# A change to a kernel

A Trainium2 kernel in raw Bass. Each change is traced through the code before it is run; then its result is given, and at the end why.

## The inputs

From the reference program:

~~~python
D_MODEL = 1024
BATCH = 1
SEQ = 512
DEPTH = 2
EPS_RMS = 1e-6
EPS_LN = 1e-5
W_CONV = D_MODEL
CONV_K = 31
W_POOL = D_MODEL
POOL_WINDOWS = (2, 4, 8, 16)
POOL_GROUPS = len(POOL_WINDOWS)
POOL_GW = W_POOL // POOL_GROUPS
W_EVEN_IN = 3 * W_CONV + 2 * W_POOL
W_EVEN_MIX = W_CONV + W_POOL
LRU_HEADS = 12
LRU_HD = 128
W_LRU = LRU_HEADS * LRU_HD
LRU_CONV_K = 4
LRU_C = 8.0
N_EVEN = (DEPTH + 1) // 2
N_ODD = DEPTH // 2
N_A_LAYERS = DEPTH // 2
N_B_LAYERS = DEPTH - N_A_LAYERS
SSM_GROUP = 16
SSM_GROUPS = D_MODEL // SSM_GROUP
SSM_STATE = 64
SSM_CHUNK = 128
DT_MIN = 1e-3
DT_MAX = 1e-1
HEAD_DIM = 64
N_HEADS = D_MODEL // HEAD_DIM
N_KV_HEADS = N_HEADS // 4
GQA_GROUP = N_HEADS // N_KV_HEADS
WINDOW = 128
ATTN_BLOCK = 128
ROPE_THETA = 500000.0
ROT_DIM = HEAD_DIM // 4
D_FF = 4 * D_MODEL
PLE_DIM = 256
RMS_EPS = 1e-6
NEG_INF = -1e30
_drawn_inputs = setup_inputs
def setup_inputs(seed=0):
    out = dict(first_inputs(seed))
    for name, value in second_inputs(seed + 1).items():
        if name != "x":
            out[name + "_2"] = value
    return out
def setup_inputs(seed=0):
    import zlib
    import numpy as np
    out = dict(_drawn_inputs(seed))
    spreads = {}
    factors = {'norm_even': 4.147,
     'conv_a_b': 8.0,
     'ln_a_g': 8.0,
     'ln_a_b': 8.0,
     'pool_b': 8.0,
     'norm_odd': 6.184,
     'b_rg': 8.0,
     'b_ig': 8.0,
     'norm_mix_2': 6.611,
     'ssm_lambda_re_2': 64.0,
     'ssm_log_dt_2': 2.714,
     'ssm_b_re_2': 3.684,
     'ssm_b_im_2': 3.704,
     'ssm_c_re_2': 3.753,
     'ssm_c_im_2': 3.718,
     'kv_norm_2': 8.0,
     'attn_sinks_2': 24.665,
     'norm_ple_2': 8.0,
     'norm_final_2': 7.99}
    for name, (base, spread) in spreads.items():
        noise = np.random.default_rng([zlib.crc32(name.encode()), seed]).standard_normal(out[name].shape)
        drawn = base * np.exp(spread * noise) if base else spread * noise
        out[name] = __import__('jax').numpy.asarray(drawn.astype(out[name].dtype))
    for name, factor in factors.items():
        out[name] = (out[name] * factor).astype(out[name].dtype)
    return out
~~~

## The kernel

This version passes the check below. Parts that the changes do not touch are left out, as marked.

~~~python
import itertools
import math
from collections import deque
from contextlib import ExitStack
import numpy as np
import concourse.bass as bass
from concourse import mybir
F32 = mybir.dt.float32
F32R = mybir.dt.float32r
ALU = mybir.AluOpType
ACT = mybir.ActivationFunctionType
AX = mybir.AxisListType
T = 512
PI = math.pi
TWO_PI_HI = 6.28125
TWO_PI_MID = float(np.float32(2 * PI - 6.28125))
TWO_PI_LO = float(np.float32(2 * PI - 6.28125 - TWO_PI_MID))
ROUND = 12582912.0
VECS = [
    ("norm_even", 8), ("conv_a_w", 31 * 8), ("conv_a_b", 8), ("ln_a_g", 8), ("ln_a_b", 8),
    ("pool_b", 8), ("pool_scale", 8), ("norm_odd", 8), ("conv_c_w", 4 * 12), ("conv_c_b", 12),
    ("b_rg", 12), ("b_ig", 12), ("lru_lambda", 12), ("final_norm", 8), ("norm_mix", 16),
    ("ssm_d", 8), ("kv_norm", 8), ("norm_mlp", 16), ("norm_ple", 16), ("norm_final", 8),
    ("sinks", 16),
]
VCOL = {}
_at = 0
for _n, _c in VECS:
# ... lines 29 to 35 stand in the diff
SP = {"lre": 0, "lim": 32, "ldt": 64}
NSP = 96
EVEN = ("G0 A0 G1 A1 B0 B1 B2 B3 G2 A2 G3 A3 S0 S1 S2 S3 P0 B4 B5 G4 A4 G5 A5 B6 S4 B7 S5 S6 S7 "
        "G6 A6 G7 A7 P1 F0 F1 F2 F3 F4 F5 F6 F7 K0 K1 K2 K3 K4 K5 K6 K7 O0 O1 O2 O3 O4 O5 O6 O7").split()
ODD = ("X0 X1 X2 X3 X4 R0 X5 X6 X7 X8 X9 X10 X11 R1 G0 G1 G2 G3 G4 G5 R2 G6 G7 G8 G9 G10 G11 "
       "O0 O1 O2 O3 O4 O5 O6 O7 Q0 Q1 Q2 Q3").split()
EVEN = [(x[0], int(x[1:])) for x in EVEN]
ODD = [(x[0], int(x[1:])) for x in ODD]
EVEN_UNIT = {
    "G": lambda c: ("in_even", 0, 8 + c), "A": lambda c: ("in_even", 0, c), "B": lambda c: ("in_even", 0, 24 + c),
    "F": lambda c: ("in_even", 0, 16 + c), "S": lambda c: ("in_even", 0, 32 + c), "P": lambda h: ("pool", 0, h),
    "K": lambda n: ("out_even", 1, n), "O": lambda n: ("out_even", 0, n),
}
ODD_UNIT = {
    "X": lambda h: ("in_odd", 0, h), "R": lambda g: ("rgig", 0, g), "G": lambda h: ("in_odd", 0, 12 + h),
    "O": lambda n: ("out_odd", 0, n), "Q": lambda n: ("out_odd4", 0, n),
}
MLP = [("up", 0), ("up", 1), ("down", 0), ("up", 2), ("down", 1), ("up", 3), ("down", 2), ("down", 3)]
def mlp_units(l):
    return [(f"up{l}", 0, 8 * q + c) if p == "up" else (f"down{l}", q, c) for p, q in MLP for c in range(8)]
CONV_AT = [4, 14, 24, 34]
TAPS = 6
PARAMETERS = 12
PX_AT = {c: c for c in range(8)}
FILL = {0: (24, 0), **{n: (4, 8) for n in range(11, 17)}, 17: (0, 14)}
FILLED = {0: ("wq", 0, 4), 2: ("wq", 0, 5), 4: ("wq", 0, 6), 6: ("wq", 0, 7), 8: ("proj1", 0, 0), 10: ("proj1", 0, 1),
          12: ("woa", 0, 0), 14: ("woa", 0, 1), 16: ("woa", 0, 2)}
ROT_AT = {0: 3, 1: 4, 3: 5, 5: 6, 7: 7}
PJ_END = {6: (0,), 7: (1, 2), 8: (3, 4), 9: (5, 6), 10: (7,)}
def att_units():
    out = [("wk", 0, 0), ("wk", 0, 1), ("wv", 0, 0), ("wv", 0, 1)] + [("wq", 0, n) for n in range(8)]
# ... lines 67 to 71 left out
IDX = {what: i for i, what in enumerate(ORDER)}
# ... lines 73 to 84 left out
    def inc(self, name, key, by=1):
        s = self.sem(name)
        self.count[name] += by
        assert (name, key) not in self.value, (name, key)
        self.value[name, key] = self.count[name]
        return s, by
    def at(self, name, key):
        s = self.sem(name)
        assert self.known is None or (name, key) in self.known, (name, key)
        return s, self.known[name, key] if self.known else 1
class Banks:
    def __init__(self, aps):
        self.queue, self.bank = deque((ap, None) for ap in aps), {}
    def take(self, key, freed_by):
        ap, before = self.queue.popleft()
        self.queue.append((ap, freed_by if isinstance(freed_by, tuple) else (freed_by, key)))
        self.bank[key] = ap
        return ap, before
    def add(self, ap, before):
        self.queue.append((ap, before))
def program(nc, ctx, known, D):
    m = Signals(nc, ctx, known)
    inc, at = m.inc, m.at
# ... lines 108 to 110 left out
    RAW = sb("RAW", [128, NR, 1024])
    sb("pad0", [128, 16])
    WH = sb("WH", [128, NS, 1024], F32R)
    WL = sb("WL", [128, NS, 1024], F32R)
    VE = sb("VE", [128, NV])
    CO = sb("CO", [128, NCC])
    MEAN = sb("MEAN", [128, 128])
    NT = 9
    TMP = sb("TMP", [128, NT, 576])
    RS = sb("RS", [128, 2, T])
    SM = sb("SM", [128, 16])
    SP4 = sb("SP4", [128, 2, 12])
    SM2 = sb("SM2", [128, 25])
    G12 = sb("G12", [128, 8])
    MG = sb("MG", [128, 8, 2])
    sb("pad1", [128, 48])
    sub = ExitStack()
    COS, SIN = sb("COS", [128, 8, 4, 128], F32, sub), sb("SIN", [128, 8, 4, 128], F32, sub)
    sub.close()
    P0h, P0l = sb("P0h", [128, 8, T], F32R), sb("P0l", [128, 8, T], F32R)
    ACC = sb("ACC", [128, T])
    SPA = sb("SPA", [128, NSP])
    PW = sb("PW", [128, 2, 5, 32])
    SW = sb("SW", [128, 12, 32])
    FT = sb("FT", [128, 2, 32])
    psum = [ctx.enter_context(nc.psum_tensor(f"B{i}", [128, 512], F32)) for i in range(8)]
# ... lines 137 to 143 stand in the diff
    scope = ExitStack()
    sub = ExitStack()
    E1hf, E1lf, E2hf, E2lf = (sb(n, [128, 8, T], F32, sub) for n in ("E1hf", "E1lf", "E2hf", "E2lf"))
    sub.close()
    E1h, E1l = sb("E1h", [128, 8, T], F32R, scope), sb("E1l", [128, 8, T], F32R, scope)
    E2h, E2l = sb("E2h", [128, 8, T], F32R, scope), sb("E2l", [128, 8, T], F32R, scope)
    UP = sb("UP", [128, 8, 30 + T], F32, scope)
    LS = sb("LS", [128, T], F32, scope)
    AG = sb("AG", [128, 8, T], F32, scope)
    scope.close()
    ssm_tables = ExitStack()
    SPT = sb("SPT", [128, NSC], F32, ssm_tables)
    BB = sb("BB", [128, 2, 32, 16], F32, ssm_tables)
    sb("pad3", [128, 32], F32, ssm_tables)
    scope = ExitStack()
    Yh, Yl = sb("Yh", [128, 12, T], F32R, scope), sb("Yl", [128, 12, T], F32R, scope)
    XP = sb("XP", [128, 2, 3 + T], F32, scope)
    XC = [sb("XC", [128, 7, T], F32, scope)]
    GT = sb("GT", [128, 4, T], F32, scope)
    IX = sb("IX", [128, 8, T], F32, scope)
    scope.close()
    scope = ExitStack()
    CA = sb("CA", [128, 3, 2, 4, 5, 32], F32, scope)
    sb("gap0", [128, 256], F32, scope)
    U4 = sb("U4", [128, 4, 4, 128], F32, scope)
    BX = sb("BX", [128, 2, 32, 32], F32, scope)
# ... lines 170 to 183 left out
    RO = sb("RO", [128, 2, T], F32, scope)
# ... lines 185 to 192 left out
    RP = sb("RP", [128, 4, T], F32, sub)
# ... lines 194 to 237 left out
    def linear(pe, what, xh, xl, chunks, freed_by, ready=None, between={}, first=False):
        i = IDX[what]
        wh, wl = weights(i)
        b, before = banks.take(what, freed_by)
        if before:
            pe.wait_ge(*at(*before))
        pe.wait_ge(*at("w_hi" if first or not ready else "w_lo", i))
        chunks = list(chunks)
        ws = {c: slice(n * 128, n * 128 + 128) for n, c in enumerate(chunks)}
        def product(w, x, c, start=False, stop=False):
            return pe.matmul(b[:, :], w[:, ws[c]], x[:, c, :], start=start, stop=stop)
        for n, c in enumerate(chunks):
            if ready:
                pe.wait_ge(*at("x_hi", (ready, c)))
            product(wh, xh, c, start=n == 0)
            if first:
                pe.matmul(CB[0][:, 0:128], MEAN[:, :], MEAN[:, :], start=True, stop=True)
                if n:
                    pe.wait_ge(*at("x_lo", (ready, chunks[n - 1])))
                    product(wh, xl, chunks[n - 1])
            elif ready:
                product(wl, xh, c)
            else:
                product(wh, xl, c)
            if n in between:
                between[n]()
        if first:
            pe.wait_ge(*at("x_lo", (ready, chunks[-1])))
            product(wh, xl, chunks[-1])
        if first or not ready:
            pe.wait_ge(*at("w_lo", i))
        for c in chunks:
            if ready and not first:
                pe.wait_ge(*at("x_lo", (ready, c)))
                last = product(wh, xl, c, stop=c == chunks[-1])
            else:
                last = product(wl, xh, c, stop=c == chunks[-1])
        last.then_inc(*inc("unit", what))
# ... lines 276 to 299 left out
    def stat_sums(pe, k, fast=False, pool=banks):
        b, before = pool.take(("sums", k), "stat_ms")
# ... lines 302 to 307 left out
        for j in range(4):
            for i, x in enumerate(sums):
# ... lines 310 to 319 left out
    def stat_spread(pe, k, pool=banks):
        b, before = pool.take(("spread", k), "ln_n" if k == "ln" else "rs")
# ... lines 322 to 324 left out
        for j in range(4):
            last = pe.transpose(b[:, j * 128:j * 128 + 128], SM[:, 8 + j:9 + j].to_broadcast([128, 128]), ident)
        last.then_inc(*inc("stat_spread", k))
    NORMS = ["even", "ln", "odd", "final", "mix", "mlp0", "ple0", "att", "mlp1", "ple1", "out"]
    def rs(k):
        return RS[:, NORMS.index(k) % 2, :]
# ... lines 331 to 345 left out
    def add_to_h(dve, what, n, key, before=None):
# ... lines 347 to 352 left out
    def sp_start(sp):
# ... lines 354 to 360 left out
        sp.dma_start(CO[:, :], D["consts"]).then_inc(*inc("ld_consts", 0, 16))
# ... lines 362 to 365 left out
    def pe_even(pe):
# ... lines 367 to 369 left out
        for n, (kind, c) in enumerate(EVEN):
            what = even_what(n)
            if kind in "GABFS":
                linear(pe, what, P0h, P0l, range(8), "evac_d", "even" if n == 0 else None,
                       {2: {5: lambda: stat_sums(pe, "even", True)}, 3: {5: lambda: spread_even(pe)}}.get(n, {}), n == 0)
            elif kind == "P":
# ... lines 376 to 378 left out
                for g in range(2):
                    for j in range(2):
                        o = 4 * c + 2 * g + j
                        b, before = banks.take(("yb", o), "evac_d")
# ... lines 383 to 392 left out
            elif kind == "K":
                linear(pe, what, E1h, E1l, range(8), "h", "yb" if c == 0 else None,
                       {2: {4: lambda: ln_mean(pe)},
                        4: {1: lambda: stat_sums(pe, "ln", True), 7: lambda: stat_spread(pe, "ln")}}.get(c, {}))
            else:
                linear(pe, what, E2h, E2l, range(8), "h", "ya" if c == 0 else None)
    def ln_mean(pe):
        b, before = banks.take("mean", "ln_sub")
# ... lines 401 to 406 left out
    def act_even(act):
# ... lines 408 to 410 left out
        for c in range(8):
            act.wait_ge(*at(f"ld_h{c}", c))
            split_hi(act, "even", c, P0h[:, c, :], H[:, c, :], vec("norm_even", c))
# ... lines 414 to 428 left out
        for n in range(len(EVEN) + 3):
# ... lines 430 to 438 left out
            if n + 1 in CONV_AT:
                conv_first(act, CONV_AT.index(n + 1))
    def conv_first(act, p):
        for c in (2 * p, 2 * p + 1):
            act.wait_ge(*at("evac_d", ("in_even", 0, c)))
# ... lines 444 to 448 left out
    def act_even_follow(act, n, s):
        kind, c = EVEN[n]
        what = even_what(n)
        if kind == "G" and s == 0:
            act.wait_ge(*at("evac_d", what))
# ... lines 454 to 457 left out
        elif kind == "S" and s == 0:
            act.wait_ge(*at("evac_d", what))
            act.activation(E1hf[:, c, :], E1hf[:, c, :], ACT.Silu).then_inc(*inc("b_silu", c))
        elif kind == "P" and s == 1:
            for o in range(4 * c, 4 * c + 4):
                act.wait_ge(*at("evac_d", ("yb", o)))
                split_hi(act, "yb", o, E1h[:, o, :], E1lf[:, o, :], vec("pool_scale", o))
        elif kind == "F" and s == 0:
            act.wait_ge(*at("evac_d", what))
# ... lines 467 to 469 left out
        elif kind == "O" and s == 0:
            norm_in_act(act, "odd", c, [("odd", P0h, vec("norm_odd", c))], what)
# ... lines 472 to 477 left out
    def act_ln(act, n):
        for i in range(9):
# ... lines 480 to 488 left out
            if i in (1, 3, 6):
                highs(act, n + 4 + (1, 3, 6).index(i))
    def norm_in_act(act, k, c, outs, h_key, fast=False):
        act.wait_ge(*at("h", h_key))
        for key, dst, g in outs:
# ... lines 494 to 503 left out
    def dve_even(dve):
# ... lines 505 to 510 left out
        for c in range(8):
            split_lo_scaled(dve, "even", c, P0l[:, c, :], H[:, c, :], vec("norm_even", c), P0h[:, c, :])
# ... lines 513 to 534 left out
    def dve_even_follow(dve, n, s, parameters):
        kind, c = EVEN[n]
        what = even_what(n)
        if kind == "G" and s == 0:
            if c > 1:
                dve.wait_ge(*at("evac_d", ("in_even", 0, c - 2)))
            scaled(dve, tmp(2 + c % 2), what, "even").then_inc(*inc("evac_d", what))
        elif kind == "A" and s == 0:
            dve.wait_ge(*at("unit", what))
            dve.wait_ge(*at("glu_sig", c))
            dve.tensor_tensor(chunk(c), banks.bank[what][:, :], tmp(2 + c % 2), ALU.mult).then_inc(*inc("evac_d", what))
        elif kind == "B" and s == 0:
# ... lines 547 to 550 left out
            scaled(dve, TMP[:, 4 + c % 2, 16:16 + T], what, "even").then_inc(*inc("evac_d", what))
# ... lines 552 to 556 left out
        elif kind == "S" and s == 0:
            scaled(dve, E1hf[:, c, :], what, "even").then_inc(*inc("evac_d", what))
        elif kind == "P" and s == 0:
            for o in range(4 * c, 4 * c + 4):
                dve.wait_ge(*at("unit", what if o % 4 == 3 else ("yb", o)))
                dve.wait_ge(*at("b_silu", o))
                dve.scalar_tensor_tensor(E1lf[:, o, :], banks.bank["yb", o][:, :], vec("pool_b", o), E1hf[:, o, :],
                                         ALU.add, ALU.mult).then_inc(*inc("evac_d", ("yb", o)))
# ... lines 565 to 567 left out
        elif kind == "F" and s == 0:
            scaled(dve, AG[:, c, :], what, "even").then_inc(*inc("evac_d", what))
# ... lines 570 to 605 left out
        elif kind == "O" and s == 1:
            split_lo_scaled(dve, "odd", c, P0l[:, c, :], H[:, c, :], vec("norm_odd", c), P0h[:, c, :])
    def what_k(n):
        return ("out_even", 1, n)
    def pool_even(pool):
# ... lines 611 to 618 left out
        for n in range(len(EVEN) + 3):
# ... lines 620 to 630 left out
            if n in CONV_AT[1:]:
                conv_sums(pool, CONV_AT.index(n) - 1)
# ... lines 633 to 639 left out
    def pool_even_follow(pool, n, s):
# ... lines 641 to 649 left out
        elif kind == "B" and s == 0:
            g = c // 2
            src = 4 + c % 2
            pool.wait_ge(*at("evac_d", what))
# ... lines 654 to 667 left out
            pool.tensor_tensor(f, f, CO[:, CC["cnt"] + 16 * g:CC["cnt"] + 16 * g + 16], ALU.mult).then_inc(*inc("win", c))
# ... lines 669 to 677 left out
    rbanks.bank = banks.bank
    def pe_odd(pe):
        for _ in range(2):
            rbanks.queue.append(banks.queue.popleft())
        for n, (kind, c) in enumerate(ODD):
# ... lines 683 to 685 left out
            if kind in "XG":
                linear(pe, what, P0h, P0l, range(8), ("x_lo", ("xc" if kind == "X" else "y", c)), "odd" if n == 0 else None)
            elif kind == "O":
                if c == 0:
                    banks.queue.extend(rbanks.queue)
                linear(pe, what, Yh, Yl, range(8), "h", "y" if c == 0 else None)
            elif kind == "R":
                pe.wait_ge(*at("w_lo", i))
                for h in range(4 * c, 4 * c + 4):
                    pe.wait_ge(*at("x_lo", ("xc", h)))
                    for j, r in enumerate("ri"):
                        b, before = rbanks.take((r, h), "evac_a")
# ... lines 698 to 701 left out
            else:
# ... lines 703 to 708 left out
                for j in range(2):
                    b, before = banks.take(("q4", 2 * c + j), "h")
# ... lines 711 to 959 left out
    def act_params(act, part):
# ... lines 961 to 968 left out
        else:
            which = {2: 3, 3: 4}[part]
            act.wait_ge(*at("par", ("angle", which)))
            act.activation(sw(which), sw(5 + which), ACT.Sin).then_inc(*inc("par_a", ("sin", which)))
    def dve_params(dve):
# ... lines 974 to 988 left out
        def cmul(o, x, y, t):
            for i, (p, q) in enumerate(((0, 0), (1, 1), (0, 1), (1, 0))):
# ... lines 991 to 1031 left out
        dve.wait_ge(*at("par_a", ("sin", 4)))
# ... lines 1033 to 1066 left out
        tt(sw(4), sw(4), sw(0), ALU.mult, name="coef")
# ... lines 1068 to 1085 left out
    def dve_turns(dve, q):
        x, y, z = SIN[:, q, :, :], COS[:, q, :, :], four(CB[1][:, :])
        if q == 0:
# ... lines 1089 to 1091 left out
            dve.wait_ge(*at("iota", 0))
# ... lines 1093 to 1101 left out
    def act_iota(act):
        act.wait_ge(*at("scan", 10))
        act.activation(CB[0][:, 0:128], CO[:, CC["iota"]:CC["iota"] + 128], ACT.Copy).then_inc(*inc("iota", 0))
    def act_turns(act, q):
        x, y = SIN[:, q, :, :], COS[:, q, :, :]
        act.wait_ge(*at("turns", (q, 2)))
        act.activation(y, x, ACT.Abs).then_inc(*inc("cos", (q, 0)))
        act.wait_ge(*at("cos", (q, 0)))
        act.activation(y, y, ACT.Sin, bias=SM2[:, 24:25], scale=-2 * PI).then_inc(*inc("cos", (q, 1)))
        act.activation(x, x, ACT.Sin, scale=-2 * PI).then_inc(*inc("sin", q))
    def dve_direct(dve):
        di = SPT[0:32, SC["d4"]:SC["d4"] + 32].unsqueeze(2).to_broadcast([32, 32, 32])
        dve.wait_ge(*at("lru_r", 11))
        dve.tensor_tensor(DI, di, ident[0:32, 0:32].unsqueeze(1).to_broadcast([32, 32, 32]), ALU.mult).then_inc(
# ... lines 1116 to 1157 left out
    def in_products(pool, q):
        powers, other = table_parts("px", q)
        job_free(pool, "px", q)
        for i, (x, y) in enumerate(((0, 0), (1, 1), (0, 1), (1, 0))):
# ... lines 1162 to 1201 left out
    def pe_square_sums(pe, chunks):
        for c in chunks:
            if c == 0:
                _, before = banks.take(("sums", "final"), "stat_ms")
# ... lines 1206 to 1212 left out
    def pe_norms(pe):
        b, before = banks.take(("spread", "mix"), "ssm_mix")
        pe.wait_ge(*at(*before))
        pe.wait_ge(*at("stat_root", "final"))
        for j in range(4):
            last = pe.transpose(b[:, j * 128:j * 128 + 128], SM2[:, 20 + j:21 + j].to_broadcast([128, 128]), ident)
        last.then_inc(*inc("stat_spread", "mix"))
        b, before = banks.take(("spread", "final"), "rs")
        pe.wait_ge(*at(*before))
        for j in range(4):
            last = pe.transpose(b[:, j * 128:j * 128 + 128], SM2[:, 16 + j:17 + j].to_broadcast([128, 128]), ident)
# ... lines 1224 to 1304 left out
    def pe_transposes(pe, q):
        pe.wait_ge(*at("px", q))
        for r in range(2):
            b, before = banks.take(("mt", q, r), "mt")
            pe.wait_ge(*at(*before))
            for g in range(4):
                last = pe.transpose(b[:, g * 128:g * 128 + 128], PX[:, q, r, g, :], ident)
# ... lines 1312 to 1319 left out
    def pe_toeplitz(pe, q):
        z = q % 3
        b, before = banks.take(("tt", q), "tt_copy")
# ... lines 1323 to 1347 left out
    def pe_v(pe, q):
        for r in range(2):
            b, before = vbanks.take(("v", q, r), "state")
# ... lines 1351 to 1370 left out
    def dve_turn_in(dve, q):
# ... lines 1372 to 1377 left out
        dve.wait_ge(*at("sin", q))
# ... lines 1379 to 1414 left out
    def pe_y(pe, q):
        z = q % 3
        b, before = ybanks.take(("y", q), "gelu")
# ... lines 1418 to 1431 left out
    def act_g(act, q):
        act.wait_ge(*at(f"g_in{q % 2}", q))
        split_hi(act, "g", q, P0h[:, q, :], GB[:, 1, q % 2, :])
    def g_lo(eng, q):
        eng.wait_ge(*at("x_hi", ("g", q)))
        eng.tensor_tensor(P0l[:, q, :], GB[:, 1, q % 2, :], P0h[:, q, :].bitcast(F32), ALU.subtract).then_inc(
# ... lines 1438 to 1440 left out
    vbanks.bank = ybanks.bank = banks.bank
    def pe_ssm(pe):
# ... lines 1443 to 1448 left out
        b, before = banks.take("u0", "u4_d")
# ... lines 1450 to 1530 left out
    def pe_glu_start(pe, chunks):
        for what in GLU[:3]:
            i = IDX[what]
            wh, wl = weights(i)
            if chunks[0] == 0:
                _, before = banks.take(what, "evac_a" if what[2] > 7 else "evac_d")
# ... lines 1537 to 1539 left out
            for c in chunks:
                pe.wait_ge(*at("g_lo7" if c == 7 else "g_lo", ("g", c)))
                ws = slice(128 * c, 128 * c + 128)
                last = mm3(pe, b[:, :], wh[:, ws], wl[:, ws], P0h[:, c, :], P0l[:, c, :], c == 0, c == 7)
            if chunks[-1] == 7:
                last.then_inc(*inc("unit", what))
    def pe_glu(pe):
        pe_glu_start(pe, range(7, 8))
        for what in GLU[3:]:
            linear(pe, what, P0h, P0l, range(8), "evac_a" if what[2] > 7 else "evac_d")
# ... lines 1550 to 1561 left out
    def dve_glu(dve):
        for n in range(9):
            if n < 8:
# ... lines 1565 to 1573 left out
                dve.tensor_tensor(s, s, banks.bank[value][:, :], ALU.mult).then_inc(*inc("evac_d", value))
                dve.wait_ge(*at("evac_d", value))
# ... lines 1576 to 1599 left out
    def pe_proj(pe, l, h, pool=banks):
# ... lines 1601 to 1604 left out
        for n in range(4):
            c = 4 * h + n
            b, before = pool.take(("pj", l, c), "evac_a")
# ... lines 1608 to 1625 left out
    def mlp_split(l, q):
        if l == 0:
            return (P2h, P2l) if q % 2 else (P0h, P0l)
        return (R2h, R2l) if q % 2 else (P1h, P1l)
    def mlp_norm(l):
        return (P0h, P0l) if l else (P1h, P1l)
    def mlp_tmp(q, c):
        return tmp(2 + c % 4)
    def pe_mlp(pe, l):
        k = f"mlp{l}"
        for part, q in MLP:
            for c in range(8):
                what = (f"{part}{l}", 0, 8 * q + c) if part == "up" else (f"down{l}", q, c)
                if part == "up":
                    linear(pe, what, *mlp_norm(l), range(8), "evac_d", k if (q, c) == (0, 0) else None)
                else:
                    linear(pe, what, *mlp_split(l, q), range(8), "h", (f"hidden{l}", q) if c == 0 else None)
# ... lines 1643 to 1661 left out
    def act_hidden(act, l, q, c):
        s = mlp_tmp(q, c)
        act.wait_ge(*at("evac_d", (f"up{l}", 0, 8 * q + c)))
        act.activation(mlp_split(l, q)[0][:, c, :], s, ACT.Square)
        act.activation(s, s, ACT.Square).then_inc(*inc("x_hi", ((f"hidden{l}", q), c)))
    def dve_hidden(dve, l, q, c):
# ... lines 1668 to 1670 left out
        dve.scalar_tensor_tensor(mlp_tmp(q, c), banks.bank[what][:, :], 0.0, rs(f"mlp{l}"), ALU.max,
                                 ALU.mult).then_inc(*inc("evac_d", what))
# ... lines 1673 to 1705 left out
    def pe_ple(pe, l):
        for n in range(8):
            linear(pe, (f"gate{l}", 0, n), *mlp_norm(l), range(8), ("h", ("ple", l, n)), f"ple{l}" if n == 0 else None)
# ... lines 1709 to 1712 left out
    def ple_outs(n):
        return [("kv", P2h, vec("kv_norm", n)), ("att", P0h, vec("norm_mix", 8 + n))]
# ... lines 1715 to 1749 left out
    def act_last_halves(act):
        b = tmp(2)
        for t in range(2):
            act.wait_ge(*at("evac_d", ("last", t)))
# ... lines 1754 to 1763 left out
    def dve_last_halves(dve):
# ... lines 1765 to 1767 left out
        for t in range(2):
            dve.tensor_tensor(b[:, half(t)], x[:, half(t)], rs("ple1")[:, half(t)], ALU.mult).then_inc(*inc("evac_d", ("last", t)))
# ... lines 1770 to 1777 left out
    def act_ple_gate(act, l, n):
        act.wait_ge(*at("evac_d", (f"gate{l}", 0, n)))
# ... lines 1780 to 1790 left out
    def dve_q_in(dve, chunks):
        for c in chunks:
            split_lo_scaled(dve, "att", c, P0l[:, c, :], H[:, c, :], vec("norm_mix", 8 + c), P0h[:, c, :])
    def dve_ple(dve):
        stat_mean(dve, "ple0")
        for c in range(8):
            if c != 1:
                scaled(dve, ple_bank(0, c), ("gate0", 0, c), "ple0").then_inc(*inc("evac_d", ("gate0", 0, c)))
            if c == 0:
                scaled(dve, ple_bank(0, 1), ("gate0", 0, 1), "ple0").then_inc(*inc("evac_d", ("gate0", 0, 1)))
# ... lines 1801 to 1808 left out
    def dve_last_ple(dve):
        stat_mean(dve, "ple1")
        for c in range(8):
            if c == 7:
                dve_last_halves(dve)
                continue
            if c != 1:
                scaled(dve, ple_bank(1, c), ("gate1", 0, c), "ple1").then_inc(*inc("evac_d", ("gate1", 0, c)))
            if c == 0:
                scaled(dve, ple_bank(1, 1), ("gate1", 0, 1), "ple1").then_inc(*inc("evac_d", ("gate1", 0, 1)))
            dve_ple_sum(dve, 1, c)
    def pool_ple(pool, l):
        for n in range(9):
            if n < 8:
                lows(pool, IDX[(f"gate{l}", 0, n)] + 4)
                if n == 0:
                    stat_root(pool, f"ple{l}")
            if l == 0 and n < 8:
                add_square(pool, "att", n)
            elif l and n < 7:
                add_square(pool, "out", n)
    def rope_bufs(key):
        kind, n = key
        if kind == "k":
            return tmp(2 * n), tmp(2 * n + 1)
        return RP[:, 2 * (n % 2), :], RP[:, 2 * (n % 2) + 1, :]
    def rope_what(key):
        return ("wk" if key[0] == "k" else "wq", 0, key[1])
    def rope_out(key):
        return KT[:, key[1], :] if key[0] == "k" else Q[:, key[1], :]
    def dve_rope_in(dve, key):
        what = rope_what(key)
        if key[0] == "q" and key[1] < 2:
            dve.wait_ge(*at("unit", ("wv", 0, 1)))
# ... lines 1843 to 1867 stand in the diff
        wh, wl = weights(IDX[what])
        pe.wait_ge(*at("w_lo", IDX[what]))
        for tb in range(4):
            if hf == 0:
                _, before = banks.take(("v", tb), "evac_a")
                pe.wait_ge(*at(*before))
            o = banks.bank["v", tb][:, 0:256]
            for kc in range(4):
                c = 4 * hf + kc
                ts, ws = slice(128 * tb, 128 * tb + 128), slice(256 * kc, 256 * kc + 256)
                pe.matmul(o, P2h[:, c, ts], wh[:, ws], start=c == 0, stop=False)
                pe.matmul(o, P2h[:, c, ts], wl[:, ws], start=False, stop=False)
                last = pe.matmul(o, P2l[:, c, ts], wh[:, ws], start=False, stop=c == 7)
            if tb == 3:
                last.then_inc(*inc("unit", what))
            elif hf:
                last.then_inc(*inc("unit", ("v", tb)))
    def act_values(act):
        act.wait_ge(*at("v_root", 0))
        for tb in range(4):
            act.wait_ge(*at("unit", ("v", tb) if tb < 3 else ("wv", 0, 1)))
            act.activation(V[:, tb, :], banks.bank["v", tb][:, 0:256], ACT.Copy,
                           scale=RK[:, tb:tb + 1]).then_inc(*inc("evac_a", ("v", tb)))
    def place(n):
        a, hp, blk = n // 8, n // 4 % 2, n % 4
        return a, 4 * a + 2 * hp, blk, (128 if blk == 0 else 0), (128 if blk == 0 else 256)
    HALF = [slice(0, 64), slice(64, 128)]
    def pe_scores(pe, n):
# ... lines 1896 to 1898 left out
        for hf in range(2):
            b, before = banks.take(("s", n, hf), "att_s")
# ... lines 1901 to 1903 left out
        for j in range(2):
            for hf, p_ in enumerate(HALF):
# ... lines 1906 to 1916 left out
    def dve_scores(dve, n, hp):
# ... lines 1918 to 1923 left out
        mv = mask[:, k0:256].unsqueeze(1).to_broadcast([128, 2, nk])
# ... lines 1925 to 1960 left out
    def pe_weights(pe, n):
        for hf in halves(n):
            b, before = banks.take(("wt", n, hf), "evac_a")
            pe.wait_ge(*at(*before))
            for h in range(4):
# ... lines 1966 to 1968 left out
                last = pe.transpose(b[:, 128 * h:128 * h + 128], s_head(n, h)[:, o:o + 128], ident)
# ... lines 1970 to 1976 left out
    def pe_out(pe, n):
        a, c0, blk, k0, nk = place(n)
        b, before = banks.take(("o", n), "x_lo")
        pe.wait_ge(*at(*before))
        if n == 0:
            pe.wait_ge(*at("evac_a", ("v", 3)))
        for i, kh in enumerate(halves(n)):
            pe.wait_ge(*at("evac_a", ("wt", n, kh)))
            for hf, p_ in enumerate(HALF):
                kv = 2 * a + hf
                last = pe.matmul(b[p_, 0:256], V[:, blk - 1 + kh, 64 * kv:64 * kv + 64],
                                 wt_buf(n, kh)[:, 256 * hf:256 * hf + 256], start=i == 0, stop=i == len(halves(n)) - 1)
        last.then_inc(*inc("unit", ("o", n)))
    def out_parts(n):
        a, c0, blk, k0, nk = place(n)
        cs, ts = slice(c0, c0 + 2), slice(128 * blk, 128 * blk + 128)
        return P1h[:, cs, ts], P1l[:, cs, ts], banks.bank["o", n][:, 0:256].rearrange("p (c t) -> p c t", c=2)
    def act_out(act, n):
        hi, lo, bv = out_parts(n)
        act.wait_ge(*at("unit", ("o", n)))
        split_hi(act, "o", n, hi, bv)
    def dve_out(dve, n):
        hi, lo, bv = out_parts(n)
        split_lo(dve, "o", n, lo, bv, hi)
    def pe_att(pe):
        linear(pe, ("wk", 0, 0), P2h, P2l, range(8), "evac_d", "kv")
        stat_sums(pe, "att")
# ... lines 2004 to 2017 stand in the diff
        def fill(n, after):
            for _ in range(FILL.get(n, (4, 9))[after]):
                next(products)
        pe_scores(pe, 0)
        for n in range(18):
            if n < 15:
                pe_scores(pe, n + 1)
            if n > 1:
                pe_out(pe, n - 2)
            fill(n, 0)
# ... lines 2028 to 2035 stand in the diff
                pass
    fbanks = Banks([])
    fbanks.bank = banks.bank
    def pe_fill(pe):
        for n in (4, 5, 6, 7):
            yield from pe_queries(pe, n)
        for h in range(2):
            yield from pe_proj(pe, 1, h, fbanks)
        for j in range(4):
            yield from pe_wo(pe, "woa", j, fbanks)
    def pe_queries(pe, n):
        what = ("wq", 0, n)
        wh, wl = weights(IDX[what])
        b, before = fbanks.take(what, "evac_d")
        pe.wait_ge(*at(*before))
        pe.wait_ge(*at("w_hi", IDX[what]))
        for c in range(8):
            ws = slice(128 * c, 128 * c + 128)
            pe.matmul(b[:, :], wh[:, ws], P0h[:, c, :], start=c == 0, stop=False)
            yield
            pe.matmul(b[:, :], wh[:, ws], P0l[:, c, :], start=False, stop=False)
            yield
        pe.wait_ge(*at("w_lo", IDX[what]))
        for c in range(8):
            last = pe.matmul(b[:, :], wl[:, 128 * c:128 * c + 128], P0h[:, c, :], start=False, stop=c == 7)
            if c == 7:
# ... lines 2062 to 2067 left out
    def pe_wo(pe, part, j, pool):
# ... lines 2069 to 2074 left out
        for m in range(2):
            n = 2 * j + m
            b, before = pool.take((part, n), ("h", wo_sum(part, n)))
# ... lines 2078 to 2093 left out
    def act_att(act):
        highs(act, IDX[("wk", 0, 0)] + 4)
        highs(act, IDX[("wk", 0, 1)] + 4)
        stat_copy(act, "att")
        highs(act, IDX[("wv", 0, 1)] + 4)
        act_values(act)
        highs(act, IDX[("wq", 0, 3)] + 4)
        for n in range(18):
            act_proj(act, 1, PJ_END.get(n - 1, ()))
            if n - 1 in FILLED:
                highs(act, IDX[FILLED[n - 1]] + 4)
            if n < 16:
                act_exp(act, n)
            if 1 < n:
                act_out(act, n - 2)
            if 0 < n < 17:
                act_weights(act, n - 1)
            if n == 3:
                act_p(act, 1)
        highs(act, IDX[("woa", 0, 3)] + 4)
        for n in range(8):
            norm_in_act(act, "mlp1", n, [("mlp1", P0h, vec("norm_mlp", 8 + n))], ("wo", 0, n))
            if n % 2 == 0:
                highs(act, IDX[("wob", 0, n // 2)] + 4)
    def dve_att(dve):
        dve_q_in(dve, (3, 4))
        stat_mean(dve, "att")
        dve_q_in(dve, (5, 6))
        dve.wait_ge(*at("stat_root", "att"))
        dve.tensor_copy(RK[:, :], SM[:, 8:12]).then_inc(*inc("v_root", 0))
        dve_q_in(dve, [7])
# ... lines 2125 to 2138 stand in the diff
            if n < 16:
                dve_scores(dve, n, 0)
                dve_scores(dve, n, 1)
# ... lines 2142 to 2148 stand in the diff
            if 0 < n < 17:
                dve_sum(dve, n - 1)
            if n < 16:
                dve_maxima(dve, n)
            if n in ROT_AT and n:
                dve_rope_in(dve, ("q", ROT_AT[n]))
            if n == 4:
                dve_p(dve, 1)
        dve_out(dve, 15)
        dve_wo(dve, "woa", 6)
        dve_wo(dve, "woa", 7)
        for n in range(9):
            if n < 8:
                dve_wo(dve, "wob", n)
            if n > 0:
                split_lo_scaled(dve, "mlp1", n - 1, P0l[:, n - 1, :], H[:, n - 1, :], vec("norm_mlp", 7 + n),
                                P0h[:, n - 1, :])
    def pool_att(pool):
# ... lines 2167 to 2183 stand in the diff
        for n in range(8):
            add_square(pool, "mlp1", n)
            if n in (0, 2, 4, 7):
                lows(pool, IDX[("wob", 0, n // 2)] + 4)
    OUT = {}
    def out_bank(j, half):
        return OUT["out", j, half]
    def pe_turn(pe, c, j):
        pe.wait_ge(*(at("weighted", (7, j // 2)) if c == 7 else at("weighted", c)))
        if ("out", j, c // 4) not in OUT:
            OUT["out", j, c // 4], before = banks.take(("out", j, c // 4), "out")
            pe.wait_ge(*at(*before))
        x = 128 * (c % 4)
        last = pe.transpose(out_bank(j, c // 4)[:, x:x + 128], PJ[:, c, 128 * j:128 * j + 128], ident)
        if c % 4 == 3:
            last.then_inc(*inc("turned", (j, c // 4)))
    def pe_end(pe):
        assert len(banks.queue) == 8
        for t in range(2):
            _, before = banks.take(("sums", ("out", t)), "stat_ms")
            pe.wait_ge(*at(*before))
        def sums(x, t, last=False):
            b = banks.bank["sums", ("out", t)]
            for j in range(2):
                p = pe.matmul(b[:, j:j + 1], x[:, 256 * t + j * 128:256 * t + j * 128 + 128], MEAN[:, 0:1],
                              start=not last and j == 0, stop=last and j == 1)
# ... lines 2210 to 2291 left out
        pool_ssm(pool)
        pool_glu(pool)
        lows(pool, IDX[("proj0", 0, 1)] + 4)
        pool_mlp(pool, 0)
        pool_ple(pool, 0)
        pool_att(pool)
        pool_mlp(pool, 1)
        pool_ple(pool, 1)
        pool_end(pool)
    def sync(sp):
        sp_start(sp)
        for i in range(NR, len(ORDER)):
            if i not in range(GLU0 + 3, GLU0 + 6):
                fetch(sp, i)
            if i == IDX[("out_even", 1, 7)] + 6:
                sp.wait_ge(*at("unit", ("out_even", 1, 7)))
                sp.dma_start(SPT[:, :], D["ssm"]).then_inc(*inc("ld_ssm", 0, 16))
            elif i in (IDX[("out_odd", 0, 0)] + 5, IDX[("out_odd", 0, 0)] + 6):
                for d in range(2):
                    sp_px_zero(sp, 2 * (i - IDX[("out_odd", 0, 0)] - 5) + d)
            elif i == GLU0 + 1:
                sp_zeros(sp)
            elif i == GLU0 + 2:
                sp_ssm(sp)
            elif i == GLU0 + 5:
                sp.wait_ge(*at("ca", 7))
                for kc in range(2):
# ... lines 2319 to 2325 stand in the diff
        for j in range(4):
            sp.wait_ge(*at("out_a", j))
            sp.wait_ge(*at("out_d", j))
            sp.dma_start(D["out"][j], Q[:, 2 * j:2 * j + 2, :]).then_inc(*inc("st_out", j, 16))
        sp.wait_ge(*at("st_out", 3))
    with nc.Block() as block:
        block.tensor(tensor)
        block.scalar(scalar)
        block.vector(vector)
        block.gpsimd(gpsimd)
        block.sync(sync)
    return m.value
def matrices(x):
    heads = [(0, 4), (1, 5), (2, 6), (3, 7), (8, 12), (9, 13), (10, 14), (11, 15)]
    cols = np.concatenate([np.arange(64) + 64 * h for pair in heads for h in pair])
    rg = np.concatenate([x["w_rg"][0], x["w_ig"][0]])
    return {
        "in_even": x["w_in_even"][0], "out_even": x["w_out_even"][0], "pool": x["pool_w"][0],
        "in_odd": x["w_in_odd"][0], "out_odd": x["w_out_odd"][0], "rgig": rg,
        "glu": x["ssm_w_glu_2"][0], "up0": x["w_up_2"][0], "down0": x["w_down_2"][0],
        "up1": x["w_up_2"][1], "down1": x["w_down_2"][1], "gate0": x["w_ple_gate_2"][0],
        "gate1": x["w_ple_gate_2"][1], "proj0": x["w_ple_proj_2"][0], "proj1": x["w_ple_proj_2"][1],
        "wk": x["w_k_2"], "wv": x["w_v_2"], "wq": x["w_q_2"][0][:, cols], "wo": x["w_o_2"][0][cols, :],
    }
def unit_tiles(what):
    name, a, b = what
    if name == "pool":
# ... lines 2353 to 2364 left out
def pack(order, mats):
    out = np.empty((len(order), 128, 8, 128), np.float32)
    for i, what in enumerate(order):
# ... lines 2368 to 2377 left out
                out[i, :, 2 * h + 1, :] = m[12 + 4 * b + h]
        else:
            for j, (r, c) in enumerate(unit_tiles(what)):
                out[i, :, j, :] = m[r * 128:r * 128 + 128, c * 128:c * 128 + 128]
    return out.reshape(len(order), 128, 1024)
def vectors(x):
    cols = []
    def add(v, n):
        cols.append(np.asarray(v).reshape(n, 128).T)
    add(x["norm_even"][0], 8)
    cols.append(x["conv_a_w"][0].reshape(31, 8, 128).transpose(2, 1, 0).reshape(128, 248))
    for n in ("conv_a_b", "ln_a_g", "ln_a_b", "pool_b", "pool_scale", "norm_odd"):
        add(x[n][0], 8)
    cols.append(x["conv_c_w"][0].reshape(4, 12, 128).transpose(2, 1, 0).reshape(128, 48))
    for n in ("conv_c_b", "b_rg", "b_ig", "lru_lambda"):
        add(x[n][0], 12)
    add(x["final_norm"], 8)
    add(x["norm_mix_2"], 16)
    add(x["ssm_d_2"][0], 8)
    add(x["kv_norm_2"], 8)
    add(x["norm_mlp_2"], 16)
    add(x["norm_ple_2"], 16)
    add(x["norm_final_2"], 8)
    heads = [8 * a + 4 * hf + 2 * hp + j for a in range(2) for hp in range(2) for hf in range(2) for j in range(2)]
    cols.append(np.repeat(x["attn_sinks_2"][0][heads][None, :], 128, axis=0))
    return np.ascontiguousarray(np.concatenate(cols, axis=1))
# ... lines 2404 to 2413 stand in the diff
    c[:, CC["mask"]:CC["mask"] + 256] = np.where(ok, 0.0, -1e30)
    for g in range(4):
        w = 2 << g
        c[:, CC["cnt"] + 16 * g:CC["cnt"] + 16 * g + 16] = w / np.minimum(np.arange(1, 17), w)
    c[:, CC["iota"]:CC["iota"] + 128] = np.arange(128)
    return c
def rope_tables():
    inv = np.float32(500000.0) ** (-np.arange(0, 16, 2, dtype=np.float32) / np.float32(16))
    ang = np.arange(T, dtype=np.float32)[None, :] * inv[:, None].astype(np.float32)
    r = np.zeros((128, 2, T), np.float32)
# ... lines 2424 to 2430 stand in the diff
        return a.reshape(32, 2, 64).transpose(1, 2, 0).reshape(128, 32)
    ldt = np.repeat(x["ssm_log_dt_2"][0][:, None], 64, axis=1)
    b = [x[n][0].reshape(32, 2, 64, 16).transpose(1, 2, 0, 3).reshape(128, 512) for n in ("ssm_b_re_2", "ssm_b_im_2")]
    c = [x[n][0].reshape(32, 2, 16, 64).transpose(1, 3, 0, 2).reshape(128, 512) for n in ("ssm_c_re_2", "ssm_c_im_2")]
    small = [gn(x["ssm_lambda_re_2"][0]), gn(x["ssm_lambda_im_2"][0]), gn(ldt)]
    large = b + c + [np.tile(x["ssm_d_2"][0].reshape(32, 32).T, (4, 1))]
    return [np.ascontiguousarray(np.concatenate(p, axis=1)) for p in (small, large)]
def build(nc, known, arrays):
    D = {n: nc.dram_tensor(f"in_{n}", a, F32, kind="ExternalInput").ap() for n, a in arrays.items()}
    for n in "ug":
        D[n] = nc.dram_tensor(n, (8, 128, 4, 128), F32, kind="Internal").ap()
    D["out"] = nc.dram_tensor("out_0", (4, 128, 2, T), F32, kind="ExternalOutput").ap()
    with ExitStack() as ctx:
        return program(nc, ctx, known, D)
def layout(x):
    t = lambda a: np.ascontiguousarray(a)
    small, large = ssm_parameters(x)
    return {
        "w": pack(ORDER, matrices(x)),
        "xT": t(x["x"][0].T.reshape(8, 128, T)),
        "pT": t(x["p_2"][:, 0].transpose(0, 2, 1).reshape(2, 2, 128, T).transpose(0, 2, 1, 3)),
        "vecs": vectors(x),
        "consts": constants(),
        "rope": rope_tables(),
        "ssm": large, "ssm_small": small, "zeros": np.zeros((128, 3840), np.float32),
    }
SHAPES = {"w": (len(ORDER), 128, 1024), "xT": (8, 128, T), "pT": (2, 128, 2, T), "vecs": (128, NV), "consts": (128, NCC),
          "rope": (128, 2, T), "ssm": (128, NSC), "ssm_small": (128, NSP),
          "zeros": (128, 3840)}
def kernel(**inputs):
# ... lines 2461 to 2463 left out
    arrays = layout({n: np.asarray(a) for n, a in inputs.items()})
# ... lines 2465 to 2468 left out
~~~

## The check

Each version is built for the chip and then run in the instruction-level simulator with its race detector on. The run must end, and the outputs must be finite and agree with the reference within bounds. A version can fail by a data race, a semaphore race, a deadlock, NaN or inf, wrong values, a read of memory that it has not written, or a refusal by the build. The simulator fills memory that was never written with NaN and refuses most reads of bytes that still belong to an earlier tile. The race detector takes semaphore waits and drains, with what follows from them, as order. Queue order serves between TensorE's matmuls and transposes, except in the row-tile case below; on another engine it does not order a compute instruction's write after an earlier compute instruction's read, whatever the distance. It also counts as data races, when nothing orders them, two engines on one PSUM bank and 32-partition quadrant, reads included; two matmuls from different row tiles of one tiling mode into one bank and quadrant; and two Pool instructions in which different Q7 cores both read or both write the same 16 partitions, the cores being counted from each operand's start partition. A wait on an engine's compute instruction covers its earlier compute instructions. Most reads of SBUF or PSUM bytes last written under another tensor's name are refused, padding included.

## Change 1, to the kernel above

~~~diff
--- before.py
+++ after.py
@@ -29,7 +29,7 @@
     VCOL[_n] = _at
     _at += _c
 NV = _at
-CC = {"ident": 0, "rot": 128, "mask": 256, "cnt": 512, "iota": 576}
+CC = {"ident": 0, "mask": 128, "cnt": 384, "iota": 448}
 NCC = 704
 SC = {"br": 0, "bi": 512, "cr": 1024, "ci": 1536, "d4": 2048}
 NSC = 2080
@@ -137,7 +137,6 @@
     banks = Banks(psum[:6])
     CB = psum[6:]
     ident = CO[:, 0:128]
-    rot = CO[:, CC["rot"]:CC["rot"] + 128]
     mask = CO[:, CC["mask"]:CC["mask"] + 256]
     sink = VE[:, VCOL["sinks"]:VCOL["sinks"] + 16]
     sb("pad2", [128, 32])
@@ -1843,25 +1842,21 @@
         elif key[0] == "q":
             dve.wait_ge(*at("rope", ("q", key[1] - 2)))
         scaled(dve, rope_bufs(key)[0], what, "att").then_inc(*inc("evac_d", what))
-    def pe_rope(pe, key):
-        b, before = banks.take(("rot", key), "rope_m")
-        pe.wait_ge(*at(*before))
-        pe.wait_ge(*at("evac_d", rope_what(key)))
-        pe.matmul(b[:, :], rot, rope_bufs(key)[0], start=True, stop=True).then_inc(*inc("unit", ("rot", key)))
-    def dve_rope_sin(dve, key):
-        dve.wait_ge(*at("unit", ("rot", key)))
-        dve.wait_ge(*at("ld_rope", 0))
-        dve.tensor_tensor(rope_bufs(key)[1], banks.bank["rot", key][:, :], RO[:, 1, :], ALU.mult).then_inc(
-            *inc("rope_m", ("rot", key)))
-    def pool_rope_cos(pool, key):
-        pool.wait_ge(*at("unit", ("rot", key)))
-        pool.wait_ge(*at("ld_rope", 0))
-        s = rope_bufs(key)[0]
-        pool.tensor_tensor(s, s, RO[:, 0, :], ALU.mult).then_inc(*inc("rope_y", key))
+    ROPES = [("k", 0), ("k", 1)] + [("q", n) for n in range(8)]
+    def sp_rope(sp, key):
+        s, t = rope_bufs(key)
+        sp.wait_ge(*at("ld_rope", (ROPES[ROPES.index(key) - 1], 3) if key != ROPES[0] else 0))
+        sp.wait_ge(*at("evac_d", rope_what(key)))
+        for n, (to, of) in enumerate(((0, 8), (8, 0), (64, 72), (72, 64))):
+            sp.dma_start(t[to:to + 8, :], s[of:of + 8, :]).then_inc(*inc("ld_rope", (key, n), 16))
+    def pool_rope(pool, key):
+        s, t = rope_bufs(key)
+        pool.wait_ge(*at("ld_rope", (key, 3)))
+        pool.tensor_tensor(s, s, RO[:, 0, :], ALU.mult).then_inc(*inc("rope_y", (key, "cos")))
+        pool.tensor_tensor(t, t, RO[:, 1, :], ALU.mult).then_inc(*inc("rope_y", (key, "sin")))
     def dve_rope_out(dve, key):
         s, t = rope_bufs(key)
-        dve.wait_ge(*at("rope_y", key))
-        dve.wait_ge(*at("rope_m", ("rot", key)))
+        dve.wait_ge(*at("rope_y", (key, "sin")))
         dve.tensor_tensor(rope_out(key), s, t, ALU.add).then_inc(*inc("rope", key))
     def pe_values(pe, hf):
         what = ("wv", 0, hf)
@@ -2004,14 +1999,9 @@
         linear(pe, ("wk", 0, 1), P2h, P2l, range(8), "evac_d")
         stat_spread(pe, "att")
         pe_values(pe, 0)
-        pe_rope(pe, ("k", 0))
-        pe_rope(pe, ("k", 1))
         pe_values(pe, 1)
-        for n in range(3):
+        for n in range(4):
             linear(pe, ("wq", 0, n), P0h, P0l, range(8), "evac_d")
-            if n:
-                pe_rope(pe, ("q", n - 1))
-        linear(pe, ("wq", 0, 3), P0h, P0l, range(8), "evac_d", between={3: lambda: pe_rope(pe, ("q", 2))})
         for _ in range(2):
             fbanks.queue.append(banks.queue.popleft())
         products = pe_fill(pe)
@@ -2028,8 +2018,6 @@
             if 0 < n < 17:
                 pe_weights(pe, n - 1)
             fill(n, 1)
-            if n in ROT_AT:
-                pe_rope(pe, ("q", ROT_AT[n]))
         banks.queue.extend(fbanks.queue)
         for j in range(4):
             for _ in pe_wo(pe, "wob", j, banks):
@@ -2125,14 +2113,11 @@
         dve_rope_in(dve, ("k", 0))
         dve_rope_in(dve, ("k", 1))
         for n in range(2):
-            dve_rope_sin(dve, ("k", n))
-        for n in range(2):
             dve_rope_out(dve, ("k", n))
         for n in range(4):
             if n < 3:
                 dve_rope_in(dve, ("q", n))
             if n > 0:
-                dve_rope_sin(dve, ("q", n - 1))
                 dve_rope_out(dve, ("q", n - 1))
         dve_rope_in(dve, ("q", 3))
         for n in range(18):
@@ -2142,7 +2127,6 @@
             if n > 2:
                 dve_out(dve, n - 3)
             if n - 2 in ROT_AT:
-                dve_rope_sin(dve, ("q", ROT_AT[n - 2]))
                 dve_rope_out(dve, ("q", ROT_AT[n - 2]))
             if n > 11:
                 dve_wo(dve, "woa", n - 12)
@@ -2167,17 +2151,17 @@
         lows(pool, IDX[("wk", 0, 0)] + 4)
         stat_root(pool, "att")
         lows(pool, IDX[("wv", 0, 0)] + 4)
-        pool_rope_cos(pool, ("k", 0))
-        pool_rope_cos(pool, ("k", 1))
+        pool_rope(pool, ("k", 0))
+        pool_rope(pool, ("k", 1))
         for n in range(4):
             if n:
-                pool_rope_cos(pool, ("q", n - 1))
+                pool_rope(pool, ("q", n - 1))
             lows(pool, IDX[("wq", 0, n)] + 4)
         for n in range(18):
-            if n and n - 1 in ROT_AT:
-                pool_rope_cos(pool, ("q", ROT_AT[n - 1]))
             if 0 < n < 17:
                 pool_weights(pool, n - 1)
+            if n and n - 1 in ROT_AT:
+                pool_rope(pool, ("q", ROT_AT[n - 1]))
             if n - 1 in FILLED:
                 lows(pool, IDX[FILLED[n - 1]] + 4)
         lows(pool, IDX[("woa", 0, 3)] + 4)
@@ -2319,7 +2303,13 @@
                     sp.dma_start(p_buf(0, kc), D["pT"][0][:, kc, :]).then_inc(*inc(f"ld_p{kc}", 0, 16))
                 sp.wait_ge(*at("unit", ("glu", 0, 8)))
                 sp.dma_start(RO[:, :, :], D["rope"]).then_inc(*inc("ld_rope", 0, 16))
-            elif i == IDX[("wq", 0, 1)] + 2:
+            if i == IDX[("wk", 0, 1)] + 6:
+                sp_rope(sp, ("k", 0))
+                sp_rope(sp, ("k", 1))
+            for n in range(8):
+                if i == IDX[("wq", 0, n)] + 6:
+                    sp_rope(sp, ("q", n))
+            if i == IDX[("wq", 0, 1)] + 2:
                 sp.wait_ge(*at("unit", ("wv", 0, 1)))
                 for kc in range(2):
                     sp.dma_start(p_buf(1, kc), D["pT"][1][:, kc, :]).then_inc(*inc(f"ld_p{kc}", 1, 16))
@@ -2404,10 +2394,6 @@
 def constants():
     c = np.zeros((128, NCC), np.float32)
     c[:, 0:128] = np.eye(128, dtype=np.float32)
-    for base in (0, 64):
-        for d in range(8):
-            c[base + d + 8, CC["rot"] + base + d] = -1.0
-            c[base + d, CC["rot"] + base + d + 8] = 1.0
     i = np.arange(128)[:, None]
     j = np.arange(256)[None, :]
     ok = (j <= i + 128) & (i + 128 - j < 128)
@@ -2424,7 +2410,7 @@
     r[:, 0, :] = 1.0
     for base in (0, 8, 64, 72):
         r[base:base + 8, 0, :] = np.cos(ang)
-        r[base:base + 8, 1, :] = np.sin(ang)
+        r[base:base + 8, 1, :] = np.sin(ang) if base % 64 else -np.sin(ang)
     return r
 def ssm_parameters(x):
     def gn(a):
~~~

### Trace

1. Hunks in order.
- `CC`: drops "rot"; mask moves to 128, cnt to 384, iota to 448; `NCC` stays 704.
- `rot = ...` removed.
- `pe_rope`, `dve_rope_sin` and `pool_rope_cos` are replaced by `sp_rope` (four DMAs of 8 partitions from `s` to `t`) and `pool_rope` (two Pool multiplies); `dve_rope_out` waits only on `rope_y (key,"sin")`.
- `pe_att`: no `pe_rope`; the wq loop runs over 4 units. These are also the removed `banks.take(("rot", key))` calls.
- `dve_att`: `dve_rope_sin` removed in three places.
- `pool_att`: `pool_rope` calls, moved after `pool_weights` inside the loop.
- `sync`: `sp_rope` calls at unit index wk1+6 and wq n+6; the wq1+2 branch becomes an `if`.
- `constants` loses rot; `rope_tables` puts -sin on bases 0 and 64.

2. Constants. ident 0..128, mask 128..384, cnt 384..448, iota 448..576, all below 704. Uses of mask, cnt and iota, the three that move, go through `CC[...]` names. `rot` has no remaining printed use. Closed.

3. Sign. The old matrix gave out[d] = -x[d+8] and out[d+8] = x[d], for bases 0 and 64. The new DMAs give t[0:8] = s[8:16], t[8:16] = s[0:8], and the same at 64/72. `base % 64` is 0 for 0 and 64 (-sin) and 8 for 8 and 72 (+sin). The arithmetic on those 32 rows agrees.

4. Semaphore `ld_rope`. The table load gives 16. Key k0 waits 16, then four DMAs raise it to 80; k1 waits `(("k",0),3)` = 80 before adding up to 144; q0 waits 144, and so on through `ROPES`. Could a partial sum satisfy a wait early? Within a key four DMAs share the semaphore, and the Trainium skill's DMA page warns that intermediate counts prove nothing. Here the only value awaited is the total of all four (`(key, 3)`), and the previous total is awaited before the next key starts. Every increment must have arrived. No semaphore race.

5. Orders around `s` and `t`. `sp_rope` waits `evac_d` of the unit, so `s` is written. Pool overwrites `s` only after `(key,3)`, when all DMAs have finished reading. `dve_rope_out` waits for the later Pool instruction, which covers the earlier one. For q2, `dve_rope_in` waits `rope (q,0)` before rewriting `RP[:,0,:]`, and the DMA into `RP[:,1,:]` waits for that `evac_d`. The chain closes. Pool operands are SBUF, start partition 0 for all three, so each core keeps its own 16 partitions; legal.

6. Could SP block for ever? Units in att order: wk0=0, wk1=1, wv0=2, wv1=3, wq0=4 ... wq7=11. At i=7 SP waits `evac_d` of wk0 and wk1; their weights are already fetched, and the stat chain needs no later fetch. At i=10 it waits for q0, whose unit 4 was fetched; Pool runs `pool_rope(q0)` before `lows` of wq1+4 = 9, which is fetched before 10. At i=13 it waits for q3; Pool needs 12 (wq4+4) only after that rope. q4: SP at 14, Pool's next lows are wq5+4 = 13. q5: SP at 15, Pool's next lows are 14. Each trip has the unit needed already fetched. `fetch` itself is left out, as is NR, so the RAW slot wait cannot be checked in full, but no cycle shows.

7. Banks. The rot takes vanish, so the bank rotation shifts. Each take still waits on the release key of the bank's previous holder, and `rope_m` keys disappear together with their takes and waits. Users of the rotation such as the v tiles still wait on `before`. wq evacuations 0..3 on DVE do not depend on later PE work: `dve_rope_in` q2 needs rope q0, which goes through SP and Pool. No cycle found.

8. What fills `t`? The old `dve_rope_sin` wrote `rope_bufs(key)[1]` in all 128 partitions from PSUM. The new one writes by `t[to:to + 8, :]` only partitions 0..15 and 64..79. Then `pool.tensor_tensor(t, t, RO[:, 1, :], ALU.mult)` reads all 128 partitions of `t`. The zero sin rows make the product zero for finite contents, but the read still takes place on partitions 16..63 and 80..127. Who wrote these?

9. Keys k: `tmp(1)` and `tmp(3)`. TMP is one long-lived tensor. `mlp_tmp` uses tmp(2..5), so tmp(3) holds finite old values under TMP's name; a writer of tmp(1) in full lies probably among left-out lines. Zero times a finite value is zero. These two keys cannot be shown to fail.

10. Keys q: `RP[:, 1, :]` for q0 and `RP[:, 3, :]` for q1. `RP = sb("RP", [128, 4, T], F32, sub)` is a scoped tensor. In printed lines only `rope_bufs` names RP. Its `s` halves (index 0 and 2) are written whole by `scaled`; its `t` halves were written whole only by the removed `dve_rope_sin`. Could an earlier full write under RP exist in a left-out line? `dve_rope_in` holds q0 and q1 with `dve.wait_ge(*at("unit", ("wv", 0, 1)))`. That unit is the last reader of P2h and P2l, so the wait indicates RP lies over bytes that still hold those operands until then. A write of RP's t rows before it would destroy values in use, and after it the printed attention code has no such write before `pool_rope(("q", 0))`. A zeroing DMA of RP would also need to come after that wait; the printed `sync` has only the `p_buf` loads at that index.

11. Therefore on q0 the Pool multiply reads partitions 16..63 and 80..127 of `RP[:, 1, :]`, 2048 bytes each, last written under another tensor's name or never. Such a read is refused. This does not depend on schedule. For q2 the full product of q0 would have filled the rows, but q0 comes first. If the bytes were merely unwritten, NaN times 0 would remain NaN, yet the read is what is met first.

12. Weighing. Order, semaphores, signs and table offsets close. The certain fault is the full-height read of `t` after a partial fill, first met at q0 (k keys lean on TMP's older values). The residual doubt is only a hidden full write of RP. Forecast: a refused read of bytes not written under RP's name.

Verdict before the run: it reads memory that it has not written, or goes out of bounds (chance of passing: 6 in 100).

### Result

The version read memory that it had not written, or went out of bounds.

~~~text
RuntimeError: Attempt to read data for sbuf tensor RP (id: 74) accessed memory that's potentially conflicting with
  - P2l (line 109, 
~~~

## Trying a fix

Steps 10 and 11 found this: the message's `RP` and `P2l` are the tensor read and a previous owner; it is cut after line 109. `RP[:, 1, :]` and `RP[:, 3, :]` need one full finite write before the first four DMAs, ordered after ("wv", 0, 1).

~~~diff
--- before.py
+++ after.py
@@ -1840,4 +1840,5 @@
         if key[0] == "q" and key[1] < 2:
             dve.wait_ge(*at("unit", ("wv", 0, 1)))
+            dve.memset(rope_bufs(key)[1], 0.0)
         elif key[0] == "q":
             dve.wait_ge(*at("rope", ("q", key[1] - 2)))
~~~

The memset follows the wait that frees the operands and precedes the `evac_d` increment on which `sp_rope` waits, so the DMAs overwrite 32 zeroed rows. Later q keys find finite products there. No semaphore count or space changes. The `k` keys read older TMP values and were not refused before RP. Residual risks are an overlapped tensor still in use at the memset, non-finite TMP contents, or an SP stall among left-out lines. Chance of passing: 80 in 100.

The patched version passed the check.

The run confirms that the refusal is gone and that steps 4 to 7 hide no second failure; the patched version was not run on a chip. The patch cures the fault and keeps the whole change. It adds two full-height DVE writes ahead of the `scaled` of q0 and q1, and adds no wait.

## Why change 1 failed

The rule is the check's own: most reads of bytes last written under another tensor's name are refused, and this Pool multiply's read is one of them, whatever the value read is then multiplied by. Before the change, `dve_rope_sin` wrote `t` at full height for each key ahead of the `dve_rope_out` that read it.

On a chip (not run) the stale rows meet `RO[:, 1, :]`, which `rope_tables` leaves at zero outside the 32 rows, so finite leftovers give zero. Only the checker objects, provided they are finite; the memset makes that certain.

The trace in hindsight. The verdict before the run was right. Steps 8, 10 and 11 decided it, and they hold. Recounted: `ld_rope` runs 16, 80, 144; the SP indices that step 6 names are 7, 10, 13, 14 and 15, counted from wk0 (q1, q2, q6 and q7 add 11, 12, 16 and 17); a row is 512 × 4 = 2048 bytes.

Step 10 inferred the overlay on P2 operands from the `unit` wait, since the allocation lines are left out; the message bears that out for P2l. Step 9 left tmp(1) to left-out lines; the patched version memsets only RP and passes, so the k keys did not fail there. Steps 6 and 7 left `fetch` and the banks partly open; the patched version keeps that order and ends.

To carry over. When a full-height producer is replaced by copies into some partitions, check that every other row the next full-height instruction reads was already written under that tensor's name, even if it is then multiplied by zero.
